# A change to a kernel

A Trainium2 kernel in raw Bass. Each change is traced through the code before it is run; then its result is given, and at the end why.

## The inputs

From the reference program:

~~~python
D_MODEL = 1024
BATCH = 1
SEQ = 256
DEPTH = 2
N_GMLP_GROUPS = 8
GMLP_GROUP_DIM = 64
GMLP_WIDTH = N_GMLP_GROUPS * GMLP_GROUP_DIM
CHUNK = 128
N_SB_HEADS = 8
SB_HEAD_DIM = 64
SB_WIDTH = N_SB_HEADS * SB_HEAD_DIM
SB_BLOCK = 128
EVEN_IN_WIDTH = 2 * GMLP_WIDTH + 3 * SB_WIDTH
EVEN_MIX_WIDTH = GMLP_WIDTH + SB_WIDTH
CONV_WIDTH = D_MODEL
CONV_K = 3
N_GROUPS = 4
EXPERTS_PER_GROUP = 8
N_EXPERTS = N_GROUPS * EXPERTS_PER_GROUP
EXPERT_TOP_K = 2
EXPERT_FF = 512
EPS = 1e-6
N_EVEN = (DEPTH + 1) // 2
N_ODD = DEPTH // 2
kernel_name = "hybrid_gmlp_stickbreak_shortconv_hmoe"
_drawn_inputs = setup_inputs
def setup_inputs(seed: int = 0) -> dict:
    key = jax.random.key(seed)
    ks = jax.random.split(key, 18)
    f32 = jnp.float32
    nrm = lambda k, shape, scale: jax.random.normal(k, shape, f32) * scale
    return {
        "x": jax.random.normal(ks[0], (BATCH, SEQ, D_MODEL), f32),
        "even_w_in": nrm(ks[1], (N_EVEN, D_MODEL, EVEN_IN_WIDTH), D_MODEL ** -0.5),
        "even_w_out": nrm(ks[2], (N_EVEN, EVEN_MIX_WIDTH, D_MODEL), EVEN_MIX_WIDTH ** -0.5),
        "gmlp_w_s": nrm(ks[3], (N_EVEN, N_GMLP_GROUPS, CHUNK, CHUNK), CHUNK ** -0.5),
        "gmlp_b_s": 1.0 + nrm(ks[4], (N_EVEN, N_GMLP_GROUPS, CHUNK), 0.1),
        "gmlp_v_gain": 1.0 + nrm(ks[5], (N_EVEN, N_GMLP_GROUPS, GMLP_GROUP_DIM), 0.05),
        "odd_w_in": nrm(ks[6], (N_ODD, D_MODEL, 3 * CONV_WIDTH), D_MODEL ** -0.5),
        "odd_conv_w": nrm(ks[7], (N_ODD, CONV_K, CONV_WIDTH), CONV_K ** -0.5),
        "odd_w_out": nrm(ks[8], (N_ODD, CONV_WIDTH, D_MODEL), CONV_WIDTH ** -0.5),
        "norm_mix": 1.0 + nrm(ks[9], (DEPTH, D_MODEL), 0.05),
        "norm_ffn": 1.0 + nrm(ks[10], (DEPTH, D_MODEL), 0.05),
        "router_group": nrm(ks[11], (DEPTH, D_MODEL, N_GROUPS), D_MODEL ** -0.5),
        "router_expert": nrm(ks[12], (DEPTH, N_GROUPS, D_MODEL, EXPERTS_PER_GROUP), D_MODEL ** -0.5),
        "w_gate": nrm(ks[13], (DEPTH, N_EXPERTS, D_MODEL, EXPERT_FF), D_MODEL ** -0.5),
        "w_up": nrm(ks[14], (DEPTH, N_EXPERTS, D_MODEL, EXPERT_FF), D_MODEL ** -0.5),
        "w_down": nrm(ks[15], (DEPTH, N_EXPERTS, EXPERT_FF, D_MODEL), EXPERT_FF ** -0.5),
        "norm_final": 1.0 + nrm(ks[16], (D_MODEL,), 0.05),
    }
def setup_inputs(seed=0):
    import zlib
    import numpy as np
    out = dict(_drawn_inputs(seed))
    spreads = {}
    factors = {}
    for name, (base, spread) in spreads.items():
        noise = np.random.default_rng([zlib.crc32(name.encode()), seed]).standard_normal(out[name].shape)
        drawn = base * np.exp(spread * noise) if base else spread * noise
        out[name] = __import__('jax').numpy.asarray(drawn.astype(out[name].dtype))
    for name, factor in factors.items():
        out[name] = (out[name] * factor).astype(out[name].dtype)
    return out
~~~

## The kernel

This version passes the check below. Parts that the changes do not touch are left out, as marked.

~~~python
from contextlib import ExitStack, contextmanager
import concourse.bass as bass
from concourse import mybir
F32 = mybir.dt.float32
F32R = mybir.dt.float32r
BF16 = mybir.dt.bfloat16
I32 = mybir.dt.int32
ALU = mybir.AluOpType
ACT = mybir.ActivationFunctionType
AX_X = mybir.AxisListType.X
P = 128
D = 1024
S = 256
# ... lines 14 to 16 left out
HD = 64
NH = 8
# ... lines 19 to 34 left out
TRI = 3
# ... lines 36 to 38 left out
L_EVEN = 0
# ... lines 40 to 46 left out
L_ODD = 7 + PER_MOE
# ... lines 48 to 88 left out
def trunk(nc, x_in, even_first, even_second, even_w_in, even_w_out, gmlp_w_s, gmlp_b_s, columns,
          odd_first, odd_w_in, odd_w_out, norm_gains, router, expert_weights_in, last_down, norm_final, out):
    with ExitStack() as ctx:
# ... lines 92 to 108 left out
        vsq = scr[:, 3584:4096]
# ... lines 110 to 116 left out
        x_raw, w_raw = opening[:, :, 0:S], opening[:, :, S:S + 512]
        xT = m[:, 0:2048].rearrange("p (k t) -> p k t", k=K)
        squares = m[:, 2056:3080]
        hT_hi = scr_halves[:, 0:2048].rearrange("p (k t) -> p k t", k=K)
        hT_lo = [w.rearrange("p (k t) -> p k t", k=K) for w in (aux_halves[:, :], scr_halves[:, 2048:4096])]
        mix_hi = [w.rearrange("p (j t) -> p j t", j=K) for w in (scr_halves[:, 0:2048], aux_halves[:, :])]
        mix_lo = [w.rearrange("p (j t) -> p j t", j=K) for w in (aux_halves[:, :], m_halves[:, 3080:5128])]
        uT_flat = m[:, 0:1024]
        uT = uT_flat.rearrange("p (j t) -> p j t", j=4)
        v = m[:, 1024:2048].rearrange("p (t c) -> p t c", t=TT)
# ... lines 127 to 134 stand in the diff
        cv = m[:, 2056:3080].rearrange("p (j t) -> p j t", j=4)
        rdiag = m[:, 2560:2560 + TT * P].rearrange("p (t c) -> p t c", t=TT)
        used_m = [0]
        def temp(cols):
            at = used_m[0]
            used_m[0] += cols
            assert used_m[0] <= 3080
            return m[:, at:at + cols]
        xg = temp(TRI * K * CAP).rearrange("p (i k c) -> p i k c", i=TRI, k=K)
# ... lines 144 to 165 left out
        ident, upto, nlin, nones = (sb(n, P) for n in ("ident", "upto", "nlin", "nones"))
# ... lines 167 to 170 left out
        count = sb("count", S + 1)
# ... lines 172 to 174 left out
        colsT = sb("colsT", 28)
        side = sb("side", 2 * S)
        att_out = side[:, :].rearrange("p (j t) -> p j t", j=2)
        token_scale = [uT_flat[:, 768:1024], side[:, 0:S]]
        scale_squared = side[:, S:2 * S]
# ... lines 180 to 184 left out
        ssv = sb("ssv", TT * NH)
        rsv = sb("rsv", TT * NH)
# ... lines 187 to 189 left out
        psum = ctx.enter_context(nc.psum_tensor("psum", [P, 8, 512], F32))
        bank = [psum[:, i, :] for i in range(8)]
        score = [psum[:, 0, :], psum[:, 1, :], psum[:, 2:4, 0:S]]
        GU, YB, XB, BB = bank[4], bank[5], bank[6], bank[7]
# ... lines 194 to 202 left out
        gains_loaded, columns_loaded, router_loaded = sem("gains_loaded"), sem("columns_loaded"), sem("router_loaded")
        final_ready, scaled = sem("final_ready"), sem("scaled")
        squared, gained, ssq_ready, final_rstd = sem("squared"), sem("gained"), sem("ssq_ready"), sem("final_rstd")
        ws_loaded, bs_loaded, out_stored = sem("ws_loaded"), sem("bs_loaded"), sem("out_stored")
# ... lines 207 to 219 left out
        gate_made, even_hi, even_lo = sem("gate_made"), sem("even_hi"), sem("even_lo")
# ... lines 221 to 226 left out
        v_ready, v_gelu = sem("v_ready"), sem("v_gelu")
        u_ready, u_gelu = sem("u_ready"), sem("u_gelu")
        ssv_ready, stdv_ready, vn_ready = sem("ssv_ready"), sem("stdv_ready"), sem("vn_ready")
        z_ready, clip_ready, ln_ready, sp_ready = sem("z_ready"), sem("clip_ready"), sem("ln_ready"), sem("sp_ready")
        s_ready, a_ready = sem("s_ready"), sem("a_ready")
        low_hi_made, low_lo_made = sem("low_hi_made"), sem("low_lo_made")
        av_ready, av_taken = sem("av_ready"), sem("av_taken")
        ws_ready = sem("ws_ready")
        gate_ready = sem("gate_ready")
# ... lines 236 to 238 left out
        pb_ready = sem("pb_ready")
# ... lines 240 to 266 left out
        def used_up(n):
# ... lines 268 to 276 left out
            if n < L_MOE[0]:
                return ((q_ready, 2), (k_ready, 2), (vv_ready, 2), (v_ready, 2), (u_ready, 2),
                        (out_half, 1), (o_ready, TT))[n - L_EVEN]
            return ((pc_ready, 2), (ph_ready, 2), (pb_ready, 2), (pc_ready, 4), (ph_ready, 4), (pb_ready, 4),
# ... lines 281 to 304 left out
        def _(sp):
            def load(n, src, dst):
                sp.dma_start(dst, src).then_inc(landed[place(n)], 16)
            def fill(n, src, dst):
# ... lines 309 to 311 left out
                if former >= 0:
                    sp.wait_ge(*used_up(former))
                load(n, src, dst)
# ... lines 315 to 317 left out
            def load_piece(n, src, part, landed_of):
                ks = pieces(n)[part]
                sp.dma_start(wide(n)[:, ks.start:ks.stop, :], piece_of(src, ks, 512)).then_inc(landed_of[part], 16)
            def load_early(l, i, part, parts):
                w = matrix(l, EARLY, i)
                n = HK // parts
                for half in range(2):
                    k = HK * half + n * part
                    sp.dma_start(early[l][i][half].rearrange("p (k f) -> p k f", k=HK)[:, n * part:n * (part + 1), :],
                                 w[:, k:k + n, :]).then_inc(early_landed[i], 16)
            def load_spare(l):
                sp.wait_ge(*((y_ready, after(l - 1, EARLY)) if l else used_up(L_EVEN)))
                sp.dma_start(spare, matrix(l, EARLY, 2)).then_inc(spare_landed, 16)
# ... lines 331 to 342 left out
            def whole(l, e, i, former):
                at = third(l, (i - 1) % TRI)
                sp.wait_ge(y_ready, after(l, former))
                sp.dma_start(ring[:, SLOT * 3 * at:SLOT * 3 * (at + 1)], expert_weights_in[l, e]).then_inc(whole_landed[at], 16)
            def turns(l, start, stop):
                with sp.Fori(start, stop) as b:
                    for i in range(TRI):
                        whole(l, b * TRI + i, i, b * TRI + (i - TRI))
            def overflow(l):
                X = xs[l]
                sp.wait_ge(extra_ready, l + 1)
                with further(sp) as each:
                    with each() as (e, r, n):
                        for mat in range(3):
                            sp.wait_ge(X[("done", "gate", "gu")[mat]], n)
                            src = matrix(l, e, mat)
                            if mat < 2:
                                dst = xb.rearrange("p (k f) -> p k f", k=K)
# ... lines 361 to 366 stand in the diff
                    load_spare(l)
# ... lines 368 to 379 stand in the diff
                load_early(l, 1, 0, 2)
                first(l, 1 + (l == 0), 2 * l)
                first(l, 2, 2 - l)
                load_early(l, 1, 1, 2)
                for e in range(EARLY + 2, FINE):
                    second(l, e)
                for i in range(TRI):
                    e = FINE + i
                    whole(l, e, i, e - TRI)
# ... lines 389 to 398 left out
                sp.wait_ge(*used_up(n + 2 - RING))
                for j in range(NP):
                    sp.dma_start(tall(n + 2)[:, j, :], last_down[l, j]).then_inc(quarter_landed[j], 16)
            for i, ks in enumerate(OPENING):
                sp.dma_start(opening[:, ks.start:ks.stop, :], piece_of(even_first, ks, S + 512)).then_inc(first_landed[i], 16)
            for i in range(len(QUARTERS)):
                load_piece(L_EVEN + 1, even_second, i, quarter_landed)
                if i == 0:
                    for t in range(TT):
                        sp.dma_start(x[:, t, :], x_in[0, t * P:(t + 1) * P, :]).then_inc(x_loaded[t], 16)
            fill(L_EVEN + 2, even_w_in[4], wide(L_EVEN + 2))
            sp.dma_start(rw, router).then_inc(router_loaded, 16)
            sp.dma_start(colsT[:, :], columns).then_inc(columns_loaded, 16)
# ... lines 412 to 416 left out
            for n, c in enumerate((2, 4, 0, 3, 5, 1)):
                if n == 0:
                    sp.wait_ge(*used_up(L_ODD - RING))
# ... lines 420 to 426 left out
            fill(L_GAIN, norm_final.partition_broadcast(P), slot(L_GAIN)[:, 0:D])
            sp.wait_ge(scaled, 1)
            sp.dma_start(out[0, 0:P, :], fin[:, 0, :]).then_inc(out_stored, 16)
            sp.wait_ge(out_stored, 16 * TT)
        @block.gpsimd
        def _(pool):
            steps = [0]
            def link(ins):
                steps[0] += 1
                ins.then_inc(pool_step, 1)
                pool.wait_ge(pool_step, steps[0])
            def ramp(t, base, step, chan, op, fill):
                link(pool.affine_select(out=t[:, :], in_=t[:, :], compare_op=op, fill=fill, base=base,
# ... lines 440 to 445 left out
            pool.memset(upto[:, :], 1.0)
            pool.memset(diag[:, :], 0.0)
            pool.memset(ones16[:, :], 1.0)
            link(pool.memset(cw[:, :], 0.0))
            ramp(ident, 0, -1, 1, ALU.not_equal, 1.0)
            ramp(below, 0, 1, -1, ALU.is_gt, 0.0)
            ramp(upto, 0, 1, -1, ALU.is_ge, 0.0)
# ... lines 453 to 457 left out
            pool.iota(count[:, :], [[1, S + 1]], base=0, channel_multiplier=0, allow_small_or_imprecise_dtypes=True)
            pool.memset(pos[:, :], 0.0)
            link(pool.iota(rank32[:, :], [[-1, NE]], base=NE, channel_multiplier=0,
# ... lines 461 to 464 left out
            for l in range(2):
                gain = gains[:, 2 * l + 1, :].unsqueeze(2)
# ... lines 467 to 469 left out
        def _(act):
            steps = [0]
            def link(ins):
                steps[0] += 1
                ins.then_inc(act_step, 1)
                act.wait_ge(act_step, steps[0])
# ... lines 476 to 478 left out
            def preload(func):
                act.activation(junk[:, preloads[0]:preloads[0] + 1], eps[:, 0:1], func)
                preloads[0] += 1
# ... lines 482 to 497 left out
            def norm_even(n):
                L, l = (L_ODD, 1) if n else (L_EVEN, 0)
# ... lines 500 to 504 left out
                def turned_hi(j):
                    act.wait_ge(turned, j + 1)
                    for kk in range(2):
                        k = 2 * j + kk
                        last = act.activation(hT_hi[:, k, :], bank[4 + j][:, kk * S:(kk + 1) * S], ACT.Copy,
                                              scale=gains[:, n, k:k + 1])
                    last.then_inc(hi_made, 1)
                preload(ACT.Sqrt)
                if n == 0:
                    act.wait_ge(gains_loaded, 16)
                    for i in range(len(PIECES)):
                        raw_hi(i)
                        weight_hi(L, i)
                    for part in range(2):
                        weight_hi(L + 1, part)
                else:
                    weight_hi(L, 0)
# ... lines 522 to 525 left out
                    weight_hi(L, 1)
                    for j in range(4):
                        turned_hi(j)
                        if j < 2:
                            weight_hi(L, 2 + j)
# ... lines 531 to 538 left out
            def norm_ffn_roots(l):
                def root(t):
                    link(act.activation(squares, x[:, t, :], ACT.Square, accum_out=ssq[:, t:t + 1]))
                    act.activation(ssq[:, t:t + 1], ssq[:, t:t + 1], ACT.Sqrt, bias=eps[:, 0:1],
                                   scale=1.0 / D).then_inc(std_ready, 1)
                def copy_turned(t):
                    act.wait_ge(x_turned, 4 * l + 2 * t + 1)
                    act.activation(xT[:, 0:HK, P * t:P * (t + 1)], bank[4 + 2 * t][:, :].rearrange("p (k q) -> p k q", k=HK),
                                   ACT.Copy).then_inc(xT_act, 1)
                preload(ACT.Sqrt)
# ... lines 549 to 554 left out
                preload(ACT.Exp)
            def even():
                L = L_EVEN
                def hi(i):
                    for half in range(2):
                        weight_hi(L + i, half)
                for part in range(2, len(QUARTERS)):
                    weight_hi(L + 1, part)
# ... lines 563 to 565 left out
                hi(2)
                hi(3)
# ... lines 568 to 570 left out
                def logs(g):
                    for i in (LATE, 0, 1):
                        act.wait_ge(clip_ready, 3 * g + (i + 1) % 3 + 1)
                        ins = act.activation(att[i], att[i], ACT.Exp)
                        if i != 1:
                            link(ins)
                    link(ins)
# ... lines 578 to 581 left out
                def weights(g):
                    for i in (0, 1, LATE):
                        act.wait_ge(s_ready, 3 * g + i + 1)
                        act.activation(piece(i), score[i], ACT.Exp).then_inc(a_ready, 1)
                logs(0)
                hi(4)
                weights(0)
                for t in range(TT):
                    act.wait_ge(v_ready, t + 1)
# ... lines 591 to 612 stand in the diff
                act.activation(mix_hi[0][:, 6:8, :], bank[4][:, :].rearrange("p (j t) -> p j t", j=2),
                               ACT.Copy).then_inc(even_hi, 1)
                hi(6)
            def odd():
                L = L_ODD
                def hi(i):
                    for half in range(2):
                        weight_hi(L + i, half)
                def mixer_hi(s):
# ... lines 622 to 625 left out
                hi(1)
                hi(2)
                hi(3)
                mixer_hi(0)
                hi(4)
                hi(5)
                hi(6)
                mixer_hi(1)
                hi(7)
            def expert(l, e):
# ... lines 636 to 638 left out
                act.activation(cmb, BB[:, 0:S], ACT.Copy).then_inc(cmb_ready, 1)
                act.wait_ge(y_ready, after(l, e))
                act.activation(yy, YB[:, 0:DP], ACT.Copy).then_inc(yy_ready, 1)
            def last_experts(l):
                for e in LAST_TWO:
# ... lines 644 to 649 left out
                    act.activation(cmb, BB[:, 0:S], ACT.Copy).then_inc(cmb_ready, 1)
            def moe(l):
                act.wait_ge(tops_ready, l + 1)
                for t in range(TT):
                    act.activation(gs[:, t, :], lg[:, t, :], ACT.Exp, bias=gneg[:, t:t + 1], scale=rstd[:, t:t + 1],
                                   accum_out=gsum[:, t:t + 1])
                    last = act.activation(ex[:, t, :], ml[:, t, 0:NE], ACT.Exp, bias=eneg[:, t:t + 1],
                                          scale=rstd[:, t:t + 1])
                last.then_inc(exps_ready, 1)
                preload(ACT.Silu)
# ... lines 660 to 666 left out
            def more_experts(l):
                X = xs[l]
                act.wait_ge(extra_ready, l + 1)
                with further(act) as each:
                    with each() as (e, r, n):
# ... lines 672 to 674 left out
                        act.activation(cmb, BB[:, 0:S], ACT.Copy).then_inc(X["evac"], 1)
# ... lines 676 to 678 left out
                    preload(ACT.Silu)
# ... lines 680 to 687 left out
            preload(ACT.Sqrt)
# ... lines 689 to 705 left out
        def _(dve):
            steps = [0]
            def link(ins):
                steps[0] += 1
                ins.then_inc(dve_step, 1)
                dve.wait_ge(dve_step, steps[0])
            def update(l):
                def add(t, c, out, count):
                    dve.wait_ge(out, count)
                    xt = x[:, t, 512 * c.start:512 * c.stop].rearrange("p (c d) -> p c d", d=512)
                    dve.tensor_tensor(xt, psum[:, 2 * t + c.start:2 * t + c.stop, :], xt, ALU.add).then_inc(x_new, 1)
# ... lines 717 to 729 left out
            def norm_even(n):
                L, l = (L_ODD, 1) if n else (L_EVEN, 0)
# ... lines 732 to 737 left out
                def turned_lo(j):
                    dve.wait_ge(hi_made, len(PIECES) + j + 1)
                    for kk in range(2):
                        k = 2 * j + kk
                        last = dve.scalar_tensor_tensor(out=hT_lo[l][:, k, :], in0=bank[4 + j][:, kk * S:(kk + 1) * S],
                                                        scalar=gains[:, n, k:k + 1], in1=hT_hi[:, k, :].bitcast(F32),
                                                        op0=ALU.mult, op1=ALU.subtract)
                    last.then_inc(lo_made, 1)
                if n == 0:
                    dve.wait_ge(gains_loaded, 16)
                    for i in range(len(PIECES)):
                        raw_lo(i)
                        weight_lo(L, i)
                    for part in range(2):
                        weight_lo(L + 1, part)
                    dve.wait_ge(consts_ready, 1)
                else:
# ... lines 755 to 758 left out
                    for j in range(4):
                        weight_lo(L, j)
# ... lines 761 to 764 left out
                for t in range(TT):
                    dve.tensor_scalar(rdiag[:, t, :], ident[:, :], rstd[:, t:t + 1], -1.0,
                                      ALU.mult, ALU.mult).then_inc(norm_diag, 1)
            def take_scales(l):
                dve.wait_ge(scales_out, l + 1)
                dve.tensor_copy(token_scale[l], bank[(2, 6)[l]][:, 0:S]).then_inc(scales_ready, 1)
                dve.wait_ge(scales_ready, l + 1)
            def per_token(scale):
                return scale.unsqueeze(1).to_broadcast([P, 2, S])
            def copy_turned(l, t):
                dve.wait_ge(x_turned, 4 * l + 2 * t + 2)
                dve.tensor_copy(xT[:, HK:K, P * t:P * (t + 1)],
                                bank[5 + 2 * t][:, :].rearrange("p (k q) -> p k q", k=HK)).then_inc(xT_dve, 1)
            def even():
                L = L_EVEN
                def lo(i):
                    for half in range(2):
                        weight_lo(L + i, half)
                for part in range(2, len(QUARTERS)):
                    weight_lo(L + 1, part)
                take_scales(0)
                for j in range(2):
                    dve.wait_ge(q_ready, j + 1)
                    dve.scalar_tensor_tensor(out=qT[:, 2 * j:2 * j + 2, :], in0=bank[j][:, :].rearrange("p (j t) -> p j t", j=2),
                                             scalar=HD ** -0.5, in1=per_token(token_scale[0]),
                                             op0=ALU.mult, op1=ALU.mult).then_inc(q_taken, 1)
                lo(2)
                for j in range(2):
                    dve.wait_ge(k_ready, j + 1)
                    dve.tensor_tensor(kT[:, 2 * j:2 * j + 2, :], bank[6 + j][:, :].rearrange("p (j t) -> p j t", j=2),
                                      per_token(token_scale[0]), ALU.mult).then_inc(k_taken, 1)
# ... lines 796 to 798 left out
                def clip(g):
                    dve.wait_ge(z_ready, g + 1)
# ... lines 801 to 808 left out
                lo(3)
                clip(0)
                softplus(0)
                for t in range(TT):
                    dve.wait_ge(vv_ready, t + 1)
                    dve.tensor_scalar(vv[:, t, :], bank[4 + t][:, :], rstd[:, t:t + 1], None, ALU.mult).then_inc(vv_taken, 1)
                lo(4)
                for t in range(TT):
                    dve.wait_ge(v_gelu, t + 1)
                    link(dve.tensor_tensor(vsq, v[:, t, :], v[:, t, :], ALU.mult))
                    ins = dve.tensor_reduce(ssv[:, NH * t:NH * (t + 1)], vsq.rearrange("p (g c) -> p g c", g=NH),
                                            AX_X, ALU.add)
                    ins.then_inc(ssv_ready, 1) if t == TT - 1 else link(ins)
                clip(1)
                dve.wait_ge(stdv_ready, 1)
                link(dve.reciprocal(rsv[:, :], ssv[:, :]))
                for t in range(TT):
                    vg = v[:, t, :].rearrange("p (g c) -> p g c", g=NH)
                    dve.tensor_tensor(vg, vg, rsv[:, NH * t:NH * (t + 1)].unsqueeze(2).to_broadcast([P, NH, HD]),
# ... lines 828 to 867 stand in the diff
                dve.wait_ge(even_hi, 6)
                dve.tensor_tensor(mix_lo[0][:, 6:8, :], bank[4][:, :].rearrange("p (j t) -> p j t", j=2),
                                  mix_hi[0][:, 6:8, :].bitcast(F32), ALU.subtract).then_inc(even_lo, 1)
                lo(6)
            def odd():
                L = L_ODD
                def lo(i):
                    for half in range(2):
                        weight_lo(L + i, half)
                def c_copy(s):
                    for j in range(2):
# ... lines 879 to 881 left out
                        dve.tensor_tensor(cbuf[:, 2 * j:2 * j + 2, :], bank[j][:, :].rearrange("p (j t) -> p j t", j=2),
                                          per_token(scale_squared), ALU.mult).then_inc(pc_taken, 1)
                def product(s):
                    for j in range(2):
                        dve.wait_ge(ph_ready, 2 * s + j + 1)
                        dve.wait_ge(pc_taken, 2 * s + j + 1)
                        dve.tensor_tensor(ybuf[:, 2 * j:2 * j + 2, PAD:], bank[2 + j][:, :].rearrange("p (j t) -> p j t", j=2),
                                          cbuf[:, 2 * j:2 * j + 2, :], ALU.mult).then_inc(y_made, 1)
                def conv(s):
# ... lines 891 to 893 left out
                    for tap in range(CONV):
                        for j in range(4):
                            w = colsT[:, tap * K + 4 * s + j:tap * K + 4 * s + j + 1]
                            src = ybuf[:, j, tap:tap + S]
                            if tap == 0:
                                ins = dve.tensor_scalar(cv[:, j, :], src, w, None, ALU.mult)
                            else:
                                ins = dve.scalar_tensor_tensor(out=cv[:, j, :], in0=src, scalar=w, in1=cv[:, j, :],
                                                               op0=ALU.mult, op1=ALU.add)
                        link(ins)
                    for j in range(2):
                        ins = dve.tensor_tensor(cv[:, 2 * j:2 * j + 2, :], cv[:, 2 * j:2 * j + 2, :],
                                                per_token(token_scale[1]), ALU.mult)
                    link(ins)
                def gate(s):
                    for j in range(2):
                        dve.wait_ge(pb_ready, 2 * s + j + 1)
                        c2 = cv[:, 2 * j:2 * j + 2, :]
                        dve.tensor_tensor(c2, bank[4 + j][:, :].rearrange("p (j t) -> p j t", j=2), c2,
                                          ALU.mult).then_inc(mix_made, 1)
# ... lines 914 to 919 left out
                lo(1)
                take_scales(1)
                link(dve.tensor_tensor(scale_squared, token_scale[1], token_scale[1], ALU.mult))
                link(dve.memset(ybuf[:, :, 0:PAD], 0.0))
                c_copy(0)
                lo(2)
                product(0)
                lo(3)
# ... lines 928 to 930 left out
                lo(4)
                c_copy(1)
                lo(5)
                product(1)
                lo(6)
# ... lines 936 to 938 left out
                lo(7)
            def fillers():
                for lt in (ml[:, :, NE:], pair8[:, :, 2:]):
                    ins = dve.memset(lt, -4 * BIG)
                link(ins)
            def route(l):
                def token_route(t):
                    dve.wait_ge(logits_ready, TT * l + t + 1)
                    raw = bank[4 + t]
                    link(dve.tensor_reduce(gmax[:, t:t + 1], raw[:, 0:G], AX_X, ALU.max))
                    link(dve.scalar_tensor_tensor(out=gs[:, t, :], in0=raw[:, 0:G], scalar=gmax[:, t:t + 1],
                                                  in1=rank32[:, 0:G], op0=ALU.is_equal, op1=ALU.mult))
                    link(dve.tensor_reduce(gidx[:, t:t + 1], gs[:, t, :], AX_X, ALU.max))
                    link(dve.tensor_scalar(pen[:, t, :], rank32[:, 0:G], gidx[:, t:t + 1], -BIG,
                                           ALU.not_equal, ALU.mult))
                    link(dve.tensor_tensor(ml[:, t, 0:NE].rearrange("p (g e) -> p g e", g=G),
# ... lines 955 to 965 left out
                dve.scalar_tensor_tensor(out=eneg, in0=top8[:, :, 0:1].rearrange("p t o -> p (t o)"), scalar=-1.0,
                                         in1=rstd[:, :], op0=ALU.mult, op1=ALU.mult).then_inc(tops_ready, 1)
# ... lines 968 to 986 left out
            def more_blocks(l):
# ... lines 988 to 992 left out
                while step < NE:
                    src, dst = sums[n % 2], sums[(n + 1) % 2]
# ... lines 995 to 1001 left out
            def at(e, t):
# ... lines 1003 to 1027 left out
            def expert(l, T, i, last=False):
# ... lines 1029 to 1033 left out
                dve.tensor_tensor(hh, GU[:, FP:2 * FP], sg, ALU.mult).then_inc(h_ready, 1)
# ... lines 1035 to 1067 left out
            def more_experts(l):
                X = xs[l]
                with further(dve) as each:
                    dve.wait_ge(wsel_ready, after(l, PAUSE + 1))
                    with each() as (e, r, n):
# ... lines 1073 to 1075 left out
                        for t in range(TT):
                            c = at(e, t)
                            last = dve.tensor_scalar(wsel[:, t, :].rearrange("p (n c) -> p n c", n=NP),
                                                     ranks.unsqueeze(1).to_broadcast([P, NP, CAP]),
                                                     pos[:, bass.ds(c, 1)], cw[:, bass.ds(c, 1)], ALU.is_equal, ALU.mult)
# ... lines 1081 to 1087 left out
                        dve.tensor_tensor(hh, GU[:, FP:2 * FP], sg, ALU.mult).then_inc(X["h"], 1)
# ... lines 1089 to 1102 left out
            for h in (1, 0):
                if h == 0:
                    dve.wait_ge(squared, 1)
                for t in range(TT):
                    last = dve.tensor_tensor(fin[:, t, :].rearrange("p (c d) -> p c d", c=NP)[:, 2 * h:2 * h + 2, :],
                                             psum[:, 2 * h:2 * h + 2, DP * t:DP * (t + 1)], gain[:, 2 * h:2 * h + 2, :], ALU.mult)
                last.then_inc(gained, 1)
            dve.wait_ge(squared, 2)
            dve.tensor_tensor(ssq[:, :], half_ssq[:, 0:2], half_ssq[:, 2:4], ALU.add).then_inc(ssq_ready, 1)
# ... lines 1112 to 1115 left out
            dve.tensor_scalar(fin[:, 0, :], fin[:, 0, :], rstd[:, 0:1], None, ALU.mult).then_inc(scaled, 1)
        @block.tensor
        def _(pe):
            def column_block(t, k):
                return x[:, t, :].rearrange("p (q k) -> p k q", k=K)[:, k, :]
            def turn_x_odd():
                def turn_x(j, t):
                    for kk in range(2):
                        last = pe.transpose(bank[4 + j][:, kk * S + t * P:kk * S + (t + 1) * P],
# ... lines 1125 to 1132 left out
            def turn_new_x(t):
                for k in range(K):
                    last = pe.transpose(bank[4 + 2 * t + k // HK][:, P * (k % HK):P * (k % HK + 1)],
# ... lines 1136 to 1138 left out
            def put_x(t):
                for part in range(NP):
                    pe.matmul(bank[part][:, DP * t:DP * (t + 1)], ident[:, :], x[:, t, DP * part:DP * (part + 1)],
                              start=False, stop=False, skip_group_check=True)
            def keep_busy(times, to=bank[0]):
# ... lines 1144 to 1149 left out
            def channels(n, banks, ready, between=None):
                l = int(n >= L_ODD)
                first = is_first(n)
                w, h = halves(n, k=K), (hT_hi, hT_lo[l])
                def product(c, k, a, b):
                    return pe.matmul(bank[banks[c // 2]][:, (c % 2) * S:(c % 2 + 1) * S],
                                     w[a][:, k, P * c:P * (c + 1)], h[b][:, k, :],
                                     start=k == 0 and a + b == 0 and not (first and c % 2),
                                     stop=k == K - 1 and a == 1, skip_group_check=first)
                def last_product(c, k, last):
                    if c % 2 and k == K - 1:
                        last.then_inc(ready, 1)
                if not first:
                    pe.wait_ge(w_lo, split_whole(n))
                    for c in range(4):
                        for k in range(K):
# ... lines 1166 to 1173 stand in the diff
                        pe.wait_ge(w_hi, split_count(n, part))
                        pe.wait_ge(hi_made, part + 1)
                        for (a, b), (made, count) in zip(PAIRS, ((None, 0), (lo_made, part + 1), (w_lo, split_count(n, part)))):
                            if made:
                                pe.wait_ge(made, count)
                            for c in range(4):
                                for k in ks:
                                    last = product(c, k, a, b)
                                if a:
                                    last_product(c, ks[-1], last)
                        continue
                    pe.wait_ge(w_lo, split_count(n, part))
                    if n != L_EVEN + 1:
                        pe.wait_ge(lo_made, len(PIECES) * l + part + 1)
                    for c in range(4):
                        for k in ks:
                            for a, b in PAIRS:
                                last = product(c, k, a, b)
                        last_product(c, ks[-1], last)
                    if between:
                        between(part)
            def tokens(n, banks, ready, between):
                w, h = halves(n, k=K), (hT_hi, hT_lo[0])
                for t in range(TT):
                    for k in range(K):
                        if t == 0 and k % HK == 0:
                            pe.wait_ge(w_lo, split_count(n, k // HK))
                        for a, b in PAIRS:
                            last = pe.matmul(bank[banks[t]][:, :], h[a][:, k, P * t:P * (t + 1)], w[b][:, k, :],
                                             start=k == 0 and a + b == 0, stop=k == K - 1 and a == 1)
                    last.then_inc(ready, 1)
                    if t == 0:
                        between()
            def project_out(n, l, wait_rows):
                mix = (mix_hi[l], mix_lo[l])
                for r in range(2):
# ... lines 1210 to 1214 left out
                    for j, t, c in order:
# ... lines 1216 to 1219 left out
                        for a, b in PAIRS:
                            last = pe.matmul(bank[2 * t + c][:, :], mix[a][:, 4 * r + j, P * t:P * (t + 1)],
# ... lines 1222 to 1228 left out
            def scales(l):
                pe.wait_ge(norm_diag, TT * (l + 1))
                for t in range(TT):
                    last = pe.matmul(bank[(2, 6)[l]][:, P * t:P * (t + 1)], nones[:, :], rdiag[:, t, :], start=True, stop=True)
                last.then_inc(scales_out, 1)
            def even():
                L = L_EVEN
                channels(L, (0, 1), q_ready)
# ... lines 1237 to 1240 left out
                channels(L + 1, (6, 7), k_ready, between=token_scales)
                def scores(h0):
                    for h in range(h0, h0 + 4, 2):
                        one_of_two = h % 4 // 2
                        for keys in range(2):
                            for r in range(2):
                                rows64, c = slice(HD * r, HD * (r + 1)), h // 2
                                lo = P * keys
                                n = S - lo
                                pe.matmul(bank[2 * keys + r][:, n * one_of_two:n * (one_of_two + 1)],
                                          kT[rows64, c, lo:lo + P], qT[rows64, c, lo:S],
                                          start=one_of_two == 0, stop=False, skip_group_check=True)
                    for keys in range(2):
                        for r in range(2):
                            n = S - P * keys
                            diagonals = bank[2 * keys + r][:, 0:2 * n].rearrange("p (b t) -> p b t", b=2)[:, :, 0:P]
                            last = pe.matmul(diagonals, ident16[:, :], diag16[:, :].unsqueeze(1).to_broadcast([P, 2, P]),
                                             start=False, stop=False, skip_group_check=True)
                    last.then_inc(z_ready, 1)
                def suffixes(g):
                    for r in range(2):
                        pe.wait_ge(sp_ready, 3 * g + r + 2)
                        pe.matmul(bank[r][:, :], nlin[:, :], att[r], start=False, stop=False, skip_group_check=True)
                    pe.wait_ge(low_lo_made, g + 1)
                    for r in range(2):
                        for half in (low_hi, low_lo):
                            two = half[:, S * r:S * (r + 1)]
                            later = bank[r][:, :].rearrange("p (b t) -> p b t", b=2)[:, :, P:S]
                            last = pe.matmul(later, nones_r[:, :], two.rearrange("p (b t) -> p b t", b=2), start=False,
                                             stop=half is low_lo, skip_group_check=True)
                        last.then_inc(s_ready, 1)
                    for half in (low_hi, low_lo):
                        for r in range(2):
                            last = pe.matmul(bank[2 + r][:, 0:S], nlin_r[:, :], half[:, S * r:S * (r + 1)], start=False,
                                             stop=half is low_lo, skip_group_check=True)
                    last.then_inc(s_ready, 1)
                def values(h0, b):
                    pe.wait_ge(a_ready, 3 * (h0 // 4 + 1))
                    for h in range(h0, h0 + 4, 2):
                        for keys in range(2):
                            for one in (h, h + 1):
                                lo = P * keys
                                n, i = S - lo, h % 4 // 2
                                a = att[2][:, S * (one % 2):S * (one % 2 + 1)] if keys else att[one % 2]
                                o = bank[b][HD * (one % 2):HD * (one % 2 + 1), S * (h % 4 // 2):S * (h % 4 // 2 + 1)]
                                last = pe.matmul(o[:, lo:S], vv[:, keys, HD * one:HD * (one + 1)],
                                                 a[:, n * i:n * (i + 1)], start=keys == 0,
                                                 stop=keys == 1, skip_group_check=True)
                    last.then_inc(av_ready, 1)
                def first_scores():
                    pe.wait_ge(scales_ready, 1)
                    pe.wait_ge(q_taken, 2)
                    pe.wait_ge(k_taken, 2)
                    scores(0)
                tokens(L + 2, (4, 5), vv_ready, first_scores)
                tokens(L + 3, (6, 7), v_ready, lambda: suffixes(0))
                pe.wait_ge(vv_taken, 2)
# ... lines 1298 to 1316 stand in the diff
            def odd():
                L = L_ODD
                for s in range(2):
                    if s:
                        pe.wait_ge(pc_taken, 2)
                    channels(L + 3 * s, (0, 1), pc_ready)
                    if s == 0:
                        scales(1)
                    if s:
                        pe.wait_ge(y_made, 2)
                    channels(L + 3 * s + 1, (2, 3), ph_ready)
                    if s:
                        pe.wait_ge(mix_made, 2)
                    channels(L + 3 * s + 2, (4, 5), pb_ready)
                pe.wait_ge(y_made, 4)
                project_out(L + 6, 1, lambda j: pe.wait_ge(mix_lo_made, j // 2 + 1))
            def gate_up(w_of, block_of, lo):
                for k in range(K):
                    for part in range(NP):
                        last = pe.matmul(GU[CAP * part:CAP * (part + 1), lo:lo + FP], block_of(k),
# ... lines 1337 to 1346 left out
            def scatter(first=False):
                for t in range(TT):
                    for part in range(NP):
                        r = slice(CAP * part, CAP * (part + 1))
                        last = pe.matmul(bank[part][:, DP * t:DP * (t + 1)], cmb[r, P * t:P * (t + 1)], yy[r, :],
# ... lines 1352 to 1541 left out
~~~

## The check

Each version is built for the chip and then run in the instruction-level simulator with its race detector on. The run must end, and the outputs must be finite and agree with the reference within bounds. A version can fail by a data race, a semaphore race, a deadlock, NaN or inf, wrong values, a read of memory that it has not written, or a refusal by the build. The simulator fills memory that was never written with NaN and refuses most reads of bytes that still belong to an earlier tile.

## Change 1, to the kernel above

~~~diff
--- before.py
+++ after.py
@@ -127,8 +127,9 @@
         qT = m[:, 2048:3072].rearrange("p (j t) -> p j t", j=4)
         kT = m[:, 3072:4096].rearrange("p (j t) -> p j t", j=4)
         vv = m[:, 4096:5120].rearrange("p (t c) -> p t c", t=TT)
-        ws = m[:, 2048:3072].rearrange("p (g s) -> p g s", g=NH)
-        bs = m[:, 3072:3584].rearrange("p (j t) -> p j t", j=4)
+        ws = [m[:, at:at + 512].rearrange("p (g s) -> p g s", g=4) for at in (2048, 3072)]
+        bs = m[:, 2560:3072].rearrange("p (j t) -> p j t", j=4)
+        mixed = m[:, 1024:2048].rearrange("p (j t) -> p j t", j=4)
         cbuf = m[:, 0:1024].rearrange("p (j t) -> p j t", j=4)
         PAD = CONV - 1
         ybuf = m[:, 1024:1024 + 4 * (S + PAD)].rearrange("p (j t) -> p j t", j=4)
@@ -361,6 +362,15 @@
                             else:
                                 dst = xb.rearrange("p (j d) -> p j d", j=4)
                             sp.dma_start(dst, src).then_inc(X["landed"], 16)
+            def load_gate_mix():
+                sp.wait_ge(z_ready, 1)
+                for half in range(2):
+                    sp.dma_start(ws[half], gmlp_w_s[:, 4 * half:4 * half + 4, :]).then_inc(ws_loaded, 16)
+            def load_gate_bias():
+                sp.wait_ge(z_ready, 2)
+                for a in range(2):
+                    src = gmlp_b_s[0].rearrange("(j a) t -> a j t", a=2)[a]
+                    sp.dma_start(bs[64 * a:64 * a + 64], src.partition_broadcast(HD)).then_inc(bs_loaded, 16)
             def experts(l):
                 if l:
                     first(l, 2, 2)
@@ -368,12 +378,14 @@
                 first(l, 0, 0)
                 first(l, 0, 1)
                 if l == 0:
+                    load_gate_mix()
                     load_spare(l)
                 first(l, 0, 2)
                 first(l, 1, 0)
                 if l == 0:
+                    load_gate_bias()
                     first(l, 1, 1)
-                sp.wait_ge(*((even_lo, 6), (pb_ready, 4))[l])
+                sp.wait_ge(*((av_ready, 2), (pb_ready, 4))[l])
                 load_early(l, 0, 0, 1)
                 first(l, 1, 2 - l)
                 first(l, 2, 1 - l)
@@ -591,22 +603,23 @@
                     act.activation(v[:, t, :], bank[6 + t][:, :], ACT.Gelu, scale=rstd[:, t:t + 1]).then_inc(v_gelu, 1)
                 act.wait_ge(ssv_ready, 1)
                 act.activation(ssv[:, :], ssv[:, :], ACT.Sqrt, bias=eps[:, 0:1], scale=1.0 / HD).then_inc(stdv_ready, 1)
-                act.wait_ge(z_ready, 2)
-                act.dma_start(ws, gmlp_w_s).then_inc(ws_loaded, 16)
-                for a in range(2):
-                    src = gmlp_b_s[0].rearrange("(j a) t -> a j t", a=2)[a]
-                    act.dma_start(bs[64 * a:64 * a + 64], src.partition_broadcast(HD)).then_inc(bs_loaded, 16)
+                preload(ACT.Exp)
                 logs(1)
-                hi(5)
                 def gelu_u(j):
                     act.wait_ge(u_scaled, j + 1)
                     act.activation(uT[:, 2 * j:2 * j + 2, :], uT[:, 2 * j:2 * j + 2, :], ACT.Gelu).then_inc(u_gelu, 1)
-                weights(1)
-                gelu_u(0)
-                gelu_u(1)
-                for j in range(4):
+                def gated_hi(j):
                     act.wait_ge(gate_made, j + 1)
                     act.activation(mix_hi[0][:, j, :], uT[:, j, :], ACT.Copy).then_inc(even_hi, 1)
+                gelu_u(0)
+                hi(5)
+                preload(ACT.Exp)
+                weights(1)
+                gated_hi(0)
+                gated_hi(1)
+                gelu_u(1)
+                gated_hi(2)
+                gated_hi(3)
                 act.wait_ge(av_taken, 1)
                 act.activation(mix_hi[0][:, 4:6, :], att_out, ACT.Copy).then_inc(even_hi, 1)
                 act.wait_ge(av_ready, 2)
@@ -828,40 +841,45 @@
                                       ALU.mult).then_inc(vn_ready, 1)
                 dve.wait_ge(av_ready, 1)
                 dve.tensor_copy(att_out, bank[6][:, :].rearrange("p (j t) -> p j t", j=2)).then_inc(av_taken, 1)
+                dve.wait_ge(ws_loaded, 32)
+                for half in range(2):
+                    dve.tensor_tensor(ws[half], ws[half], upto[:, :].unsqueeze(1).to_broadcast([P, 4, P]),
+                                      ALU.mult).then_inc(ws_ready, 1)
                 softplus(1)
                 def scale_u(j):
                     dve.wait_ge(u_ready, j + 1)
                     dve.tensor_tensor(uT[:, 2 * j:2 * j + 2, :], bank[4 + j][:, :].rearrange("p (j t) -> p j t", j=2),
                                       per_token(token_scale[0]), ALU.mult).then_inc(u_scaled, 1)
-                scale_u(0)
-                dve.wait_ge(ws_loaded, 16)
-                for j in range(2):
-                    dve.tensor_tensor(ws[:, 4 * j:4 * j + 4, :], ws[:, 4 * j:4 * j + 4, :],
-                                      upto[:, :].unsqueeze(1).to_broadcast([P, 4, P]), ALU.mult).then_inc(ws_ready, 1)
-                lo(5)
-                dve.wait_ge(bs_loaded, 32)
-                dve.wait_ge(columns_loaded, 16)
+                def mix_out(j):
+                    dve.wait_ge(gate_ready, 2)
+                    g3 = bank[6 + j // 2][:, S * (j % 2):S * (j % 2 + 1)].rearrange("p (c t) -> p c t", c=2)
+                    return dve.scalar_tensor_tensor(out=mixed[:, j, :].rearrange("p (c t) -> p c t", c=2), in0=g3,
+                                                    scalar=colsT[:, 24 + j:25 + j],
+                                                    in1=bs[:, j, :].unsqueeze(1).to_broadcast([P, 2, P]),
+                                                    op0=ALU.mult, op1=ALU.add)
                 def gated(j):
-                    if j % 2 == 0:
-                        dve.wait_ge(gate_ready, j // 2 + 1)
-                    g3 = bank[6 + j // 2][:, S * (j % 2):S * (j % 2 + 1)].rearrange("p (c t) -> p c t", c=2)
-                    mixed = vsq[:, S * (j % 2):S * (j % 2 + 1)]
-                    link(dve.scalar_tensor_tensor(out=mixed.rearrange("p (c t) -> p c t", c=2), in0=g3,
-                                                  scalar=colsT[:, 24 + j:25 + j],
-                                                  in1=bs[:, j, :].unsqueeze(1).to_broadcast([P, 2, P]),
-                                                  op0=ALU.mult, op1=ALU.add))
                     dve.wait_ge(u_gelu, j // 2 + 1)
-                    dve.tensor_tensor(uT[:, j, :], mixed, uT[:, j, :], ALU.mult).then_inc(gate_made, 1)
+                    dve.tensor_tensor(uT[:, j, :], mixed[:, j, :], uT[:, j, :], ALU.mult).then_inc(gate_made, 1)
                 def gated_lo(j):
                     dve.wait_ge(even_hi, j + 1)
                     dve.tensor_tensor(mix_lo[0][:, j, :], uT[:, j, :], mix_hi[0][:, j, :].bitcast(F32),
                                       ALU.subtract).then_inc(even_lo, 1)
+                scale_u(0)
+                dve.wait_ge(bs_loaded, 32)
+                dve.wait_ge(columns_loaded, 16)
+                for j in range(4):
+                    last = mix_out(j)
+                link(last)
                 gated(0)
+                gated(1)
+                lo(5)
                 scale_u(1)
                 gated_lo(0)
-                for j in range(1, 4):
-                    gated(j)
-                    gated_lo(j)
+                gated_lo(1)
+                gated(2)
+                gated_lo(2)
+                gated(3)
+                gated_lo(3)
                 dve.wait_ge(even_hi, 5)
                 dve.tensor_tensor(mix_lo[0][:, 4:6, :], att_out, mix_hi[0][:, 4:6, :].bitcast(F32),
                                   ALU.subtract).then_inc(even_lo, 1)
@@ -1166,8 +1184,8 @@
                             for a, b in PAIRS:
                                 last = product(c, k, a, b)
                         last_product(c, K - 1, last)
-                        if between and c == 2:
-                            between()
+                        if between:
+                            between(c)
                     return
                 for part, ks in enumerate(pieces(n)):
                     if n == L_EVEN:
@@ -1298,19 +1316,25 @@
                 pe.wait_ge(v_gelu, 1)
                 values(0, 6)
                 scores(4)
-                channels(L + 4, (4, 5), u_ready, between=lambda: suffixes(1))
-                pe.wait_ge(av_taken, 1)
-                pe.wait_ge(v_gelu, 2)
-                pe.wait_ge(ws_ready, 2)
-                pe.wait_ge(vn_ready, 2)
-                for j in range(4):
-                    for c in range(2):
-                        for g in (2 * j, 2 * j + 1):
-                            last = pe.matmul(bank[6 + j // 2][HD * (g % 2):HD * (g % 2 + 1),
-                                                              S * (j % 2) + P * c:S * (j % 2) + P * (c + 1)],
-                                             v[:, c, HD * g:HD * (g + 1)], ws[:, g, :], start=True, stop=True)
-                    if j % 2:
-                        last.then_inc(gate_ready, 1)
+                def gate_mix():
+                    pe.wait_ge(av_taken, 1)
+                    pe.wait_ge(v_gelu, 2)
+                    pe.wait_ge(ws_ready, 2)
+                    pe.wait_ge(vn_ready, 2)
+                    for j in range(4):
+                        for c in range(2):
+                            for g in (2 * j, 2 * j + 1):
+                                last = pe.matmul(bank[6 + j // 2][HD * (g % 2):HD * (g % 2 + 1),
+                                                                  S * (j % 2) + P * c:S * (j % 2) + P * (c + 1)],
+                                                 v[:, c, HD * g:HD * (g + 1)], ws[g // 4][:, g % 4, :], start=True, stop=True)
+                        if j % 2:
+                            last.then_inc(gate_ready, 1)
+                def after_block(c):
+                    if c == 1:
+                        gate_mix()
+                    elif c == 2:
+                        suffixes(1)
+                channels(L + 4, (4, 5), u_ready, between=after_block)
                 pe.wait_ge(u_scaled, 1)
                 values(4, 4)
                 project_out(L + 5, 0, lambda j: pe.wait_ge(even_lo, j + 1 if j < 4 else 4 + (j - 2) // 2))
~~~

### Trace

1. The hunks in the diff's order.
- Views of `m`: `ws` becomes two halves at 2048:2560 and 3072:3584, `bs` moves to 2560:3072, and `mixed` is new at 1024:2048.
- SP: `load_gate_mix` (`z_ready` 1, `ws_loaded` +32) and `load_gate_bias` (`z_ready` 2, `bs_loaded` +32) are new. The wait before `load_early(0, 0, 0, 1)` goes from `even_lo` 6 to `av_ready` 2.
- ACT: the two kinds of DMA leave, two `preload(ACT.Exp)` arrive, `gelu_u(0)` moves before `hi(5)`, and `gated_hi(0)` and `gated_hi(1)` now come before `gelu_u(1)`.
- DVE: the `ws` mask comes before `softplus(1)`; four `mix_out` go to `mixed`; `gated`, `lo(5)`, `scale_u(1)` and `gated_lo` are reordered.
- PE `channels`: `between(c)` is called after every block c.
- PE `even`: `gate_mix` runs after block 1 of `channels(L + 4)` and `suffixes(1)` after block 2.

2. Does the early `ws` load overwrite live q or k? `scores(0)` uses c = h//2 = 0 and 1, so it reads `qT` columns 2048:2560 and `kT` columns 3072:3584. `z_ready` 1 comes from the last matmul of `scores(0)`, and matmuls complete in program order per the Trainium skill (TensorE page). `scores(4)` uses c = 2 and 3: 2560:3072 and 3584:4096. Both `ws` halves lie clear of that. `bs` takes 2560:3072 only after `z_ready` 2, and `rdiag` (2560:2816) was read by `scales(0)` long before. These loads are ordered.

3. Shapes and counts. `ws[half]` is [128, 4, 128] against `gmlp_w_s[:, 4*half:4*half+4, :]`; the old DMA of the whole tensor into [128, 8, 128] suggests the same layout. DVE waits for the full 32, so neither partial completion can satisfy the wait early. `ws_ready` reaches 2, and PE indexes `ws[g // 4][:, g % 4, :]`, which selects the same group as before.

4. Can SP arrive too late with these loads? `whole` addresses `SLOT * 3 * at` with `at` up to 2, which indicates nine slots, though `RING` itself is left out. With nine, the two `first` calls before `load_gate_mix` wait for q and k, and the next two for vv and v. None of these needs `bs` or `ws`. No cycle shows in the printed lines.

5. `mixed` covers exactly `v`. `mix_out` waits for `gate_ready` 2, which comes after the last gate matmul (j = 3), so every PE read of `v` is finished. ACT finished its GELU of `v` before, and the DVE accesses to `v` are covered too, since PE waits for `vn_ready` 2 before the gate matmuls. `link(last)` separates the four writes from `gated(0)`. That overlay closes.

6. `load_early` after `av_ready` 2: the bytes of `early[0][0]` are left out. What that wait orders is `values(4, 4)` and everything before it on PE, so reads of `att`, `vv` and both `ws` halves are complete. `bs` and `mixed` are read later, at 2560:3072 and 1024:2048; whether the region avoids them cannot be read from the printed lines.

7. PE inside `channels(L + 4)`. Block c = 1 ends with `u_ready` 1, then `gate_mix` waits for `av_taken` 1, `v_gelu` 2, `ws_ready` 2 and `vn_ready` 2. On DVE all of these come before `softplus(1)` and `scale_u(0)`. Banks 6 and 7 are free: `av_taken` covers the copy out of bank 6 and `v_gelu` 2 covers bank 7. Block c = 2 is followed by `suffixes(1)`, fed by `softplus(1)`, which is fed by `logs(1)`. ACT runs `logs(1)` before `gelu_u(0)`. Only this non-first call passes a `between`; `channels(L + 1, ...)` takes the path with `between(part)` only if `is_first` holds, as the old no-argument call on the other path implies. No deadlock.

8. The cross waits of ACT and DVE in the reordered tail. `gelu_u(0)` needs `u_scaled` 1, given after `u_ready` 1. `gated(0)` and `gated(1)` need `u_gelu` 1. `gated_hi(0)` needs `gate_made` 1. `scale_u(1)` stands before `gated_lo(0)`, so `gelu_u(1)` gets `u_scaled` 2. `gated(2)` needs `u_gelu` 2, `gated_lo(2)` needs `even_hi` 3, and the last, `gated_lo(3)`, needs `even_hi` 4. Every wait has an increment that comes first.

9. What does `gated_hi(0)` overwrite? `mix_hi[0]` is `scr_halves[:, 0:2048]`, and `hT_hi` is `scr_halves[:, 0:2048]` as well. `mix_hi[0][:, 0, :]` is therefore the same 256 columns as `hT_hi[:, 0, :]`, and j = 1 is the same as k = 1. `channels(L + 4)` uses `h = (hT_hi, hT_lo[l])` and reads every k for every block c, c = 3 included. The writes must follow `u_ready` 2.

10. Is that order present? Before the change, ACT ran both `gelu_u` calls first, and `gelu_u(1)` waits for `u_scaled` 2, which DVE gives after `u_ready` 2. Now ACT passes these waits before `gated_hi(0)`: `u_scaled` 1 (from `u_ready` 1, block 1), the waits inside `hi(5)`, `s_ready` 4 to 6 in `weights(1)`, and `gate_made` 1. The last `s_ready` comes from `suffixes(1)`, issued after block 2 and before any matmul of block 3. `gate_made` 1 comes from `gated(0)`, which needs `gate_ready` 2 (after block 1) and `u_gelu` 1. DVE issues `gated(0)` and `gated(1)` before `scale_u(1)`, so the `u_ready` 2 wait lies after them. Nothing printed carries the end of block 3 to ACT.

11. Can `hi(5)` supply the missing order? The body of `weight_hi` is left out. If it waits for the split buffer to come free, the user that matters is the previous one in that buffer. `norm_even(0)` splits matrix L and then parts 0 and 1 of L + 1 before L can have been used up, so at least two split buffers exist. With two alternating buffers, matrix 5 follows matrix 3, and the wait would be `v_ready` 2, not `u_ready` 2. A one-buffer scheme would order it, but the early split of L + 1 speaks against that.

12. `gated_lo` writes `mix_lo[0]`, the same bytes as `hT_lo[0]`, also read by block 3. It stands after `scale_u(1)`, whose `u_ready` 2 wait covers it. Only the ACT half lost its order.

13. In time the two accesses lie close: after `suffixes(1)` PE has 24 matmuls of block 3 ahead, while ACT has three exponentials and then the copy into k = 0. Block 3 reads k = 0 at its start and k = 1 soon after, so actual values may survive, yet no semaphore orders the write after the read.

14. The extra `preload` calls take columns of `junk`, whose width is left out; they are a small open risk at the build. The fault met first is the unordered ACT write by `gated_hi(0)` and `gated_hi(1)` into `hT_hi` against the block 3 matmul reads. It does not depend on the schedule unless an unseen wait in `hi(5)` closes it. The forecast is a data race on `scr` columns 0:512.

Verdict before the run: it fails with a data race (chance of passing: 17 in 100).

### Result

The version failed with a data race.

~~~text
RaceCondition: Single-core race (core 0)
WRITE(scr_halves0) without proper synchronization with prior op READ(scr_halves0) which is PE instruction #442, but this WRITE is only synchronized with PE instructions through #439.
Prior Instruction I-2981 :  PE Matmult out=[dt.float32@psum_set+2816:[[4096, 128], [1, 256]]] in=[dt.float32r@scr_halves0_set:[[4096, 128], [1, 256]], dt.float32r@ring_halves6_set+384:[[4096, 128], [1, 128]]] start_tensor_calc=False stop_tensor_calc=False tile_size=(128, 128) tile_position=(0, 0) 
Current Instruction I-739 : ACT Activation wait:S[gate_made]>=1 out=[dt.float32r@scr_halves0_set:[[4096, 128], [1, 256]]] in=[dt.float32@m_set:[[5128, 128], [1, 256]], 0, 1, 0] func=ActivationFunctionType.Copy  update:S[even_hi]++1
~~~

## Trying a fix

Steps 9 to 11 found this: the ACT copy after `gate_made` 1 writes `scr_halves0`, which PE #442, a block 3 matmul (weight offset 384), reads; its order reaches only #439. A direct `u_ready` 2 wait before `gated_hi(0)` supplies it and keeps the change's order.

~~~diff
--- before.py
+++ after.py
@@ -616,4 +616,5 @@
                 preload(ACT.Exp)
                 weights(1)
+                act.wait_ge(u_ready, 2)
                 gated_hi(0)
                 gated_hi(1)
~~~

The second `u_ready` increment sits on the last block 3 matmul, so all reads of `hT_hi` precede both early copies; later copies follow on the same queue. PE reaches that increment without any `gated_hi` result, so no wait cycle appears. `gated_lo` already follows `u_ready` 2 through `scale_u(1)`. The remaining risk is the earlier `load_early`, whose destination is left out, but `av_ready` 2 likely covers its former users. Chance of passing: 88 in 100.

The patched version passed the check.

The pass confirms that the missing order was the fault, and `u_ready` 2 cures it; the patched version was not run on a chip. It gives up the overlap of `gated_hi(0)` and `gated_hi(1)` with block 3, and keeps the rest of the change. Moving `gelu_u(1)` ahead of `gated_hi(0)` would bring back the wait that carried the order; that was not run. The forecast on the destination of `load_early` guessed at left-out lines.

## Why change 1 failed

Engines run in parallel unless a semaphore orders them (the Trainium skill, architecture page), so a write over a matmul operand needs a wait on the end of its last reader. Before the change `gelu_u(1)`, ahead of every such copy, carried that wait through `u_scaled` 2. The hazard exists on a chip; whether the copy would really overtake the read there is not run.

The trace in hindsight. Steps 9 and 10 decided it. Step 12 rightly leaves the `gated_lo` writes covered.

Step 7 is loose in "On DVE all of these come before": `v_gelu` is incremented by ACT; DVE only waits for it. Its conclusion stands.

Steps 4 and 11 rested on left-out lines: the slot count and the body of `weight_hi`. In step 11, "before L can have been used up" does not follow from the printed lines: the waits shown in `channels(L)` need no split of L + 1, so the count of split buffers was a guess. The message settles step 11, since `hi(5)` supplied no order that reaches the read. The patched version, with the same new loads, overlays and `preload` calls, settles for the simulator the doubts of steps 3, 4, 6 and 14.

To carry over. When a write into bytes that another engine reads is moved ahead of other work on its own engine, find which wait had carried the end of the last of those reads, and check that the write still follows that wait or another one that covers the reads.
